# A change to a kernel

A Trainium2 kernel in Tile for eight cores. Each change is traced through the code before it is run; then its result is given, and at the end why.

## The inputs

From the reference program:

~~~python
D_MODEL = 2048
BATCH = 1
SEQ = 256
DEPTH = 1
CTX_LEN = 256
GRID_W = 64
RW_HEAD = 64
RW_WIDTH = D_MODEL // 2
RW_HEADS = RW_WIDTH // RW_HEAD
DECAY_LORA = 64
AAA_LORA = 64
CONV_W = 3
GN_EPS = 64e-5
MLA_HEADS = 8
QK_NOPE = 128
QK_ROPE = 64
QK_DIM = QK_NOPE + QK_ROPE
V_HEAD = 128
MLA_WIDTH = MLA_HEADS * V_HEAD
Q_LORA = 512
KV_LORA = 256
ROPE_BASE = 10000.0
Q_BLOCK = 128
EPS = 1e-6
IN_WIDTHS = (3 * RW_WIDTH,
             RW_WIDTH,
             2 * DECAY_LORA,
             2 * AAA_LORA,
             Q_LORA,
             KV_LORA,
             QK_ROPE,
             MLA_WIDTH,
             2 * D_MODEL)
IN_WIDTH = sum(IN_WIDTHS)
kernel_name = "hybrid_rwkv7_mla_prefix_dit_block"
f32 = jnp.float32
_drawn_inputs = setup_float32
def setup_float32(seed: int = 0) -> dict:
    key = jax.random.key(0)
    ks = iter(jax.random.split(key, 32))
    nrm = lambda shape, s: jax.random.normal(next(ks), shape, f32) * s
    D = D_MODEL
    conv_centre = jnp.array([0.0, 1.0, 0.0], f32)[None, :, None]
    return {
        "x": nrm((BATCH, SEQ, D), 1.0),
        "c": nrm((BATCH, D), 1.0),
        "ctx": nrm((BATCH, CTX_LEN, D), 1.0),
        "c_ctx": nrm((D,), 1.0),
        "norm_w": 1.0 + nrm((DEPTH, D), 0.05),
        "w_mod": nrm((DEPTH, D, 3 * D), 0.5 * D ** -0.5),
        "b_mod": nrm((DEPTH, 3 * D), 0.01),
        "w_in": nrm((DEPTH, D, IN_WIDTH), D ** -0.5),
        "conv_rkv": conv_centre + nrm((DEPTH, CONV_W, 3 * RW_WIDTH), 0.2),
        "w0": jax.random.uniform(next(ks), (DEPTH, 2, RW_WIDTH), f32, -4.0, 1.0),
        "w_decay_up": nrm((DEPTH, 2, DECAY_LORA, RW_WIDTH), 0.1 * DECAY_LORA ** -0.5),
        "a0": nrm((DEPTH, 2, RW_WIDTH), 0.5),
        "w_a_up": nrm((DEPTH, 2, AAA_LORA, RW_WIDTH), 0.5 * AAA_LORA ** -0.5),
        "k_k": 0.85 + nrm((DEPTH, RW_WIDTH), 0.05),
        "k_a": 1.0 + nrm((DEPTH, RW_WIDTH), 0.05),
        "r_k": nrm((DEPTH, RW_HEADS, RW_HEAD), 0.1),
        "ln_x_w": 1.0 + nrm((DEPTH, RW_WIDTH), 0.05),
        "ln_x_b": nrm((DEPTH, RW_WIDTH), 0.01),
        "q_norm_w": 1.0 + nrm((DEPTH, Q_LORA), 0.05),
        "w_uq": nrm((DEPTH, Q_LORA, MLA_HEADS * QK_DIM), Q_LORA ** -0.5),
        "kv_norm_w": 1.0 + nrm((DEPTH, KV_LORA), 0.05),
        "w_ukv": nrm((DEPTH, KV_LORA, MLA_HEADS * (QK_NOPE + V_HEAD)), KV_LORA ** -0.5),
        "q_gain": 1.0 + nrm((DEPTH, QK_DIM), 0.05),
        "k_gain": 1.0 + nrm((DEPTH, QK_DIM), 0.05),
        "w_branch_rwkv": nrm((DEPTH, RW_WIDTH, D), RW_WIDTH ** -0.5),
        "w_branch_mla": nrm((DEPTH, MLA_WIDTH, D), MLA_WIDTH ** -0.5),
        "w_out": nrm((DEPTH, D, D), D ** -0.5),
    }
def setup_float32(seed=0):
    import zlib
    import numpy as np
    out = dict(_drawn_inputs(seed))
    spreads = {}
    factors = {'c_ctx': 2.721,
     'norm_w': 3.056,
     'b_mod': 6.903,
     'w_decay_up': 64.0,
     'k_k': 200.0,
     'k_a': 5.99,
     'ln_x_w': 189.801,
     'ln_x_b': 200.0,
     'q_norm_w': 33.243,
     'w_uq': 6.361,
     'kv_norm_w': 34.882,
     'q_gain': 34.015,
     'k_gain': 34.458}
    for name, (base, spread) in spreads.items():
        noise = np.random.default_rng([zlib.crc32(name.encode()), seed]).standard_normal(out[name].shape)
        drawn = base * np.exp(spread * noise) if base else spread * noise
        out[name] = __import__('jax').numpy.asarray(drawn.astype(out[name].dtype))
    for name, factor in factors.items():
        out[name] = (out[name] * factor).astype(out[name].dtype)
    return out
def setup_inputs():
    return {k: jnp.asarray(v).astype(jnp.bfloat16) for k, v in setup_float32(0).items()}
~~~

## The kernel

This version passes the check below. Parts that the changes do not touch are left out, as marked.

~~~python
import numpy as np
import ml_dtypes
import concourse.bass as bass
import concourse.tile as tile
from concourse import mybir
ALL = ("core_a", "core_b", "hbm")
DUMP = None
def input_shard_spec():
    return {
        "w0": (None, None, ALL),
        "w_decay_up": (None, None, None, ALL),
        "a0": (None, None, ALL),
# ... lines 13 to 37 left out
    bf = np.concatenate([c.astype(np.float32) for c in cols], 1).astype(ml_dtypes.bfloat16)
# ... lines 39 to 55 left out
def kernel(tc, ins, outs):
    nc = tc.nc
    bf = mybir.dt.bfloat16
# ... lines 59 to 61 left out
    OP = mybir.AluOpType
    V, A, G, T = nc.vector, nc.scalar, nc.gpsimd, nc.tensor
# ... lines 64 to 70 left out
    def rsqrt(pool, out, v, n, name, iters=2, eng=None):
# ... lines 72 to 91 left out
    def after(inst, other, sync=True):
# ... lines 93 to 102 left out
    pspool = tc.tile_pool(name="ps", bufs=1, space=bass.MemoryType.PSUM)
    ET = mybir.EngineType
    manual = tc.manual_schedule(engines={ET.PE, ET.DVE, ET.Activation})
    with cpool as cp, wpool as wp, mpool as mp, pspool as pp, manual:
        def ps(shape, dt=f32, tag="rw"):
            return pp.tile(shape, dt, tag=tag, bufs={"rw": 2, "rd": 2, "pj": 2, "ml": 2}[tag], name=tag)
# ... lines 109 to 112 left out
        A.dma_start(out=rowsA[0:16, :], in_=ins["c"][0].rearrange("(r f) -> r f", f=128))
        A.dma_start(out=rowsA[16:32, :], in_=ins["c_ctx"][:].rearrange("(r f) -> r f", f=128))
        cb = cp.tile([128, cb_np.shape[1]], bf, name="cb")
        cbt = nc.inline_tensor(cb_np, name="cbt")
        A.dma_start(out=cb[:], in_=cbt[:, :])
        cf = cp.tile([128, 128], f32, name="cf")
        A.dma_start(out=cf[:], in_=nc.inline_tensor(cf_np, name="cft")[:, :])
        identf = cf[:]
        ident, LE, LT, GE, GT, HB = [cb[:, i * 128:(i + 1) * 128] for i in range(6)]
        Ipk, I64, B2 = cb[:, 768:800], cb[:, 800:864], cb[:, 864:866]
# ... lines 123 to 145 left out
        G.dma_start(out=rowsN[9:25, :], in_=ins["norm_w"][0].rearrange("(r f) -> r f", f=128))
# ... lines 147 to 154 left out
        G.dma_start(out=rows8[2:6, :], in_=ins["q_norm_w"][0].rearrange("(r f) -> r f", f=128))
        G.dma_start(out=rows8[6:8, :], in_=ins["kv_norm_w"][0].rearrange("(r f) -> r f", f=128))
        G.dma_start(out=oneh[:], in_=cbt[0:8, bass.ds(pid, 1)])
# ... lines 158 to 165 left out
        DTb = cp.tile([128, 2, 8, 128], bf, name="DTb")
# ... lines 167 to 175 left out
        def wload(name, n, off, step, gate=None, tag=None, parts=2, free=0):
            t = wp.tile([128, 16, n], bf, name=name, tag=tag or name)
            m = 16 // parts
            for hf in range(parts):
                i = SP.dma_start(
                    out=t[:, m * hf:m * hf + m, :],
                    in_=w_in[:, m * hf:m * hf + m, bass.ds(pid * step + off, n)] if step
                    else w_in[:, m * hf:m * hf + m, off:off + n],
                )
                if gate is not None and hf >= free:
                    after(i, gate)
            return t
        pr = ps([128, 32], bf, "ml")
# ... lines 189 to 211 left out
            prb = ps([128, 256], f32, "ml")
# ... lines 213 to 221 left out
        def xtrans(b, gs=(0, 1)):
            for g in gs:
                pt = ps([128, 8, 128], bf, ("rw", "rd", "pj", "rw")[b])
                for k in range(8):
                    kt = 8 * g + k
# ... lines 227 to 239 left out
        pmod = ps([128, 4, 2], f32, "ml")
# ... lines 241 to 252 left out
            pwarm = ps([128, 512], f32, "ml")
# ... lines 254 to 268 left out
        prn = ps([128, 29], bf, "rd")
# ... lines 270 to 283 left out
        pr2 = ps([128, 7], bf, "ml")
        T.transpose(pr2[:], rowsB[:], cb[0:7, 0:7])
        psc = ps([128, 1], f32, "ml")
# ... lines 287 to 300 left out
        hT = mp.tile([128, 16, 512], bf, name="hT", tag="hT")
# ... lines 302 to 329 left out
        loA = mp.tile([128, 8, 512], bf, name="loA", tag="loA")
        pl = ps([128, 512], f32, "rw")
        puk = ps([128, 512], f32, "rd")
# ... lines 333 to 342 left out
        lp = late.__enter__()
        lastlo = V.tensor_scalar(lo[:, 256:512], pl[:, 256:512], scol[:], None, OP.mult)
        broadcast(loA[:, :, 256:512], lo[:, 256:512], "lorc")
# ... lines 346 to 351 left out
        after(G.memset(DTb[:], 0.0), lastlo)
# ... lines 353 to 361 left out
        A.copy(ub_k[:, 0, 2:258], puk[:, 0:256])
        A.activation(losq[:], pl[:], AF.Square)
        proj(puk, w_k, 1)
        plss = ps([128, 4], f32, "ml")
# ... lines 366 to 368 left out
        lssA = mp.tile([128, 8, 4], f32, name="lssA")
        lastls = V.tensor_copy(lss[:], plss[:])
        broadcast(lssA[:], lss[:], "lss")
        w_v = wload("w_v", 128, 2048, 128, lastlo)
        cm = cp.tile([128, 5, 2, 32], mybir.dt.uint8, name="cm")
        after(SP.dma_start(
            out=cm[:].rearrange("p a b c -> p (a b c)"), in_=nc.inline_tensor(cm_np, name="cmt")[:, :]
        ), lastls)
        wuq = wp.tile([128, 4, 192], bf, name="wuq")
# ... lines 378 to 385 stand in the diff
        rope = cp.tile([128, 2, 2, 64], f32, name="rope")
        after(SP.dma_start(
            out=rope[:].rearrange("p a b c -> p (a b c)"), in_=nc.inline_tensor(rope_np, name="ropet")[:, :]
        ), lastls)
        w_zr = wload("w_zr", 128, 3072, 128, lastls)
        gb = mp.tile([128, 256], bf, name="gb")
        after(SP.dma_start(out=gb[:], in_=bm[bass.ds(pid * 256 + 4096, 256)].partition_broadcast(128)), lastls)
        w_zm = wload("w_zm", 128, 5184, 128, lastls, tag="w_v")
        w_gm = wload("w_gm", 256, 8256, 256, lastls)
        w_gr = wload("w_gr", 256, 6208, 256, lastls)
        wbm = wp.tile([128, 8, 256], bf, name="wbm", tag="w_lo")
        after(SP.dma_start(out=wbm[:], in_=ins["w_branch_mla"][0].rearrange("(kt p) n -> p kt n", p=128)), lastls)
        wbr = wp.tile([128, 8, 256], bf, name="wbr", tag="w_k")
        after(SP.dma_start(out=wbr[:], in_=ins["w_branch_rwkv"][0].rearrange("(kt p) n -> p kt n", p=128)), lastls)
        wo = wp.tile([128, 16, 256], bf, name="wo")
        after(SP.dma_start(out=wo[:], in_=ins["w_out"][0].rearrange("(kt p) n -> p kt n", p=128)), lastls)
        wg = wp.tile([128, 16, 256], bf, name="wg")
        after(SP.dma_start(out=wg[:], in_=w_mod[:, :, bass.ds(pid * 256 + 4096, 256)]), lastls)
# ... lines 404 to 406 left out
        ), lastls)
# ... lines 408 to 411 left out
        G.tensor_scalar(kah[:, 1:2], ka_c, -0.5, 1.0, OP.mult, OP.add)
# ... lines 413 to 427 left out
        puv = ps([128, 512], f32, "pj")
        pws = []
        def warm2(n):
            pwarm = ps([128, 512], f32, "pj")
# ... lines 432 to 434 left out
            pw = ps([128, 2, 256], f32, "ml" if hb else "rw")
# ... lines 436 to 449 left out
        A.activation(twd[:, 0:256], loA[:, 0, 0:256], AF.Tanh)
        A.copy(ub_k[:, 1, 2:258], puk[:, 256:512])
        mk_pw(0)
        thas = [lp.tile([128, 512], bf, tag="tha", bufs=2, name="tha") for _ in range(2)]
        def mk_tha(c):
            cs = slice(256 * c, 256 * c + 256)
            pa = ps([128, 2, 256], f32, "rd")
            for d in range(2):
                T.matmul(pa[:, d, :], wau[:, d, :], loA[:, 1, cs], start=True, stop=True)
            for d in range(2):
                A.activation(thas[d][:, cs], pa[:, d, :], AF.Tanh, scale=0.5, bias=a0h[:, d:d + 1])
        pkf = conv(1, ub_k, 2, "rw")
        mk_tha(0)
        A.activation(ksq[:], pkf, AF.Square, scale=kk_c)
        mk_lw(0)
        V.tensor_scalar(kx[:], pkf, kk_c, None, OP.mult)
        A.activation(twd[:, 256:512], loA[:, 0, 256:512], AF.Tanh)
        warm2(2)
        pss = ps([128, 8], f32, "ml")
# ... lines 469 to 471 left out
        V.tensor_scalar(kss[:], pss[:], 1e-12, None, OP.add)
        rsqrt(mp, krs[:], kss[:], 8, "rk")
# ... lines 474 to 477 left out
        bet = lp.tile([128, 2, 512], bf, name="bet", tag="bet")
        KK = lp.tile([128, 2, 512], bf, name="KK", tag="KK")
        bh = lp.tile([128, 2, 512], bf, name="bh")
        Kh = lp.tile([128, 2, 512], bf, name="Kh")
        rho = lp.tile([128, 2, 256], bf, name="rho")
        kms = lp.tile([128, 2, 256], bf, name="kms")
# ... lines 484 to 489 stand in the diff
            pc = ps([128, 512], f32, ("rw", "rd", "ml")[i])
            for b in range(4):
                T.matmul(pc[:, b * 128:b * 128 + 128], lw[:, b, d, :], allm[d][i], start=True, stop=True)
            keep[d][0].append(pc)
        for d in range(2):
# ... lines 495 to 502 left out
            V.tensor_scalar(na[:], thas[d][:], -0.5, -0.5, OP.mult, OP.add)
# ... lines 504 to 507 left out
        pkb = ps([128, 512], f32, "ml")
# ... lines 509 to 513 left out
        V.tensor_tensor(kkn[:], kx[:], pkb[:], OP.mult)
        V.tensor_copy(kT[:], pkf)
        cum(1, 0)
# ... lines 517 to 522 stand in the diff
            A.activation(E1[:], pcs[0][:], AF.Exp)
            A.activation(E3[:], pcs[1][:], AF.Exp, scale=-1.0)
            V.tensor_tensor(bn[:], na[:], kkn[:], OP.mult)
            V.tensor_tensor(kap[:, d, :], kkn[:], E1[:], OP.mult)
            V.tensor_tensor(bet[:, d, :], bn[:], E3[:], OP.mult)
# ... lines 528 to 536 left out
        for d in range(2):
            pcs, E2, E4, bn, km, fm, E3 = keep[d][:7]
            G.tensor_scalar(fm[:], thas[d][:], kah[:, 0:1], kah[:, 1:2], OP.mult, OP.add)
            G.tensor_tensor(km[:], fm[:], kT[:], OP.mult)
            G.tensor_tensor(KK[:, d, :], km[:], E3[:], OP.mult)
        Rt = lp.tile([128, 2, 8, 128], bf, name="Rt", tag="Rt")
        bht = lp.tile([128, 8, 128], bf, name="bht", tag="thw", bufs=2)
        Kht = lp.tile([128, 8, 128], bf, name="Kht", tag="kap2")
        Vt = lp.tile([128, 4, 128], bf, name="Vt")
        NT = lp.tile([128, 2, 8, 128], bf, name="NT", tag="NT")
        AkT = lp.tile([128, 2, 8, 128], bf, name="AkT", tag="AkT")
        Bb = lp.tile([128, 2, 4, 128], bf, name="Bb", tag="lw")
        Bk = lp.tile([128, 2, 4, 128], bf, name="Bk", tag="thw", bufs=2)
        X = lp.tile([128, 2, 8, 32], bf, name="X")
        DT = lp.tile([128, 2, 8, 32], bf, name="DT")
        TR = lp.tile([128, 2, 8, 128], bf, name="TR")
        def tposes(src, tag="rw"):
# ... lines 554 to 558 left out
        def amat(dst, lhs, rhs, h, half, mask, tag, pool=False):
            pm = ps([128, 2, 2, 128], f32, tag)
# ... lines 561 to 581 left out
            px = ps([128, 8, 32], f32, "rd")
# ... lines 583 to 585 left out
        def st_dt(h):
            V.transpose(DT[:, h].rearrange("p s c -> p (s c)"), D[:, h].rearrange("p s c -> p (s c)"))
            for q in range(4):
                V.tensor_copy(
                    DTb[32 * q:32 * q + 32, h, :, 32 * q:32 * q + 32], DT[32 * q:32 * q + 32, h]
# ... lines 591 to 593 left out
        def st_px2(h):
            px = ps([128, 8, 32], f32, "rd")
            for s in range(8):
                T.matmul(px[:, s, :], DTb[:, h, s, :], X[:, h, s, :], start=True, stop=True)
            pxs[h] = px
        fills = []
        pur = ps([128, 512], f32, "pj")
        def f_r(part):
            return lambda: proj(pur, w_r, 0, range(4 * part, 4 * part + 4))
        def fill(n=1):
            for _ in range(n):
                if fills:
                    fills.pop(0)()
        def f_rt():
            ptk = tposes(kap)
            A.copy(Rt[:, :, :, 0:64], ptk[:].rearrange("p s (h c) -> p h s c", h=2))
        def f_vt():
            ptv = ps([128, 4, 128], bf, "rw")
            for b in range(4):
                T.transpose(ptv[:, b, :], vT[:, b * 128:b * 128 + 128], ident)
            A.copy(Vt[:], ptv[:])
        def f_ak(h, half):
            return lambda: amat(AkT, KK, kap, h, half, strict, "rw", True)
        def f_pak(h):
            def run():
                pak = ps([128, 8, 64], f32, "rw")
                for s in range(8):
                    T.matmul(
                        pak[:, s, :], AkT[:, h, s, :], Vt[:, s // 2, 64 * h:64 * h + 64], start=True, stop=True
# ... lines 623 to 672 stand in the diff
                for f in fs:
                    f()
            return run
        def evac_u(pu, ub, S):
            A.copy(ub[:, :, 2:258], pu.rearrange("p (s t) -> p s t", s=S))
        def f_vconv():
            st["pv"] = conv(2, ub_v, 2, "pj")
        def f_vT():
            A.copy(vT[:], st["pv"])
        def f_rc():
            evac_u(pur[:, 0:256], ub_r, 1)
        def f_rconv():
            st["pr"] = conv(0, ub_r, 1, "pj")
        def f_rT():
            A.copy(rT[:], st["pr"])
        Pd = [
            lp.tile([128, 8, 64], bf, tag="tha" if q < 2 else "na", bufs=2, name="Pd") for q in range(4)
        ]
        def mk_pd(E, q):
            return E.tensor_tensor(
                Pd[q][:], I64.unsqueeze(1).to_broadcast([128, 8, 64]),
# ... lines 694 to 702 left out
            def run():
                st_tp[name] = tposes(src, tag)
            return run
        def f_rt():
            ptk = tposes(kap)
            A.copy(Rt[:, :, :, 0:64], ptk[:].rearrange("p s (h c) -> p h s c", h=2))
        def f_bh(d):
            def run():
                V.tensor_tensor(bh[:, d, :], keep[d][3][:], keep[d][2][:], OP.mult)
            return run
        def f_bht():
            ptb = tposes(bh, "rw")
            A.copy(bht[:], ptb[:])
        def f_kht():
            ptK = tposes(Kh, "rw")
            A.copy(Kht[:], ptK[:])
        f_bh(0)()
        f_bh(1)()
        for h in range(2):
# ... lines 722 to 727 stand in the diff
        st_pred(0, 0)
        mk_pd(V, 0)
# ... lines 730 to 735 stand in the diff
                pm = ps([128, 2, 2, 128], f32, "rw")
                for b2 in range(2):
                    b = 2 * half + b2
                    for d in range(2):
                        T.matmul(
                            pm[:, b2, d, :], KK[64 * h:64 * h + 64, d, b * 128:b * 128 + 128],
                            kap[64 * h:64 * h + 64, d, b * 128:b * 128 + 128], start=True, stop=True,
                        )
                st["ak", h, half] = pm
            return run
        def ev_ak(h, half):
            def run():
                dv = AkT[:, h, 4 * half:4 * half + 4, :].rearrange("p (b d) c -> p b d c", d=2)
                mk = strict[:].unsqueeze(1).to_broadcast([128, 2, 2, 128])
                A.copy(dv, st["ak", h, half][:])
                pmask.append(G.tensor_tensor(dv, dv, mk, OP.mult))
            return run
        def pe_vt():
            st["vt"] = ps([128, 4, 128], bf, "rw")
            for b in range(4):
                T.transpose(st["vt"][:, b, :], vT[:, b * 128:b * 128 + 128], ident)
        def ev_vt():
            A.copy(Vt[:], st["vt"][:])
        def pe_pak(h):
            def run():
                st["pak"] = ps([128, 8, 64], f32, "rw")
                for s in range(8):
                    T.matmul(
                        st["pak"][:, s, :], AkT[:, h, s, :], Vt[:, s // 2, 64 * h:64 * h + 64],
                        start=True, stop=True,
                    )
            return run
        def ev_pak(h):
            return lambda: A.copy(Rt[:, h, :, 64:128], st["pak"][:])
        def pe_tp(name, src):
            def run():
                st[name] = tposes(src, "rw")
            return run
        def nop():
            pass
        slots = [
# ... lines 777 to 789 stand in the diff
            V.transpose(DT[:, h].rearrange("p s c -> p (s c)"), D[:, h].rearrange("p s c -> p (s c)"))
        def st_dtb(h):
            for q in range(4):
                V.tensor_copy(
                    DTb[32 * q:32 * q + 32, h, :, 32 * q:32 * q + 32], DT[32 * q:32 * q + 32, h]
# ... lines 795 to 813 left out
            sb[1]()
        st_dta(0)
        st_pred(1, 4)
# ... lines 817 to 824 stand in the diff
        prod = lp.tile([128, 256], bf, name="prod")
# ... lines 826 to 871 stand in the diff
        def f_qt():
            pq = ps([128, 4, 128], f32, "pj")
            for s in range(4):
                for h in range(2):
                    hh = slice(64 * h, 64 * h + 64)
                    T.matmul(pq[hh, s, :], TR[:, h, s, 0:64], Bb[:, h, s, :], start=True, stop=True)
            V.tensor_tensor(
                QT[:].rearrange("p (b d) t -> p b d t", d=2), pq[:].rearrange("p (b d) t -> p b d t", d=2),
                rho[:].rearrange("p d (b t) -> p b d t", t=128), OP.add,
            )
        py = []
        def f_intra(h):
            def run():
                py.append(ps([128, 256], f32, "rw"))
                hh = slice(64 * h, 64 * h + 64)
                for b in range(2):
                    for d in range(2):
                        s = 2 * b + d
                        o = py[h][hh, b * 128:b * 128 + 128]
                        T.matmul(o, Vt[:, b, hh], Bk[:, h, s, :], start=d == 0 and b == 0, stop=False)
                        T.matmul(o, TR[:, h, s, 64:128], Bb[:, h, s, :], start=False, stop=False)
            return run
        zs = {}
        def f_z(w, name, part):
            def run():
                if part == 0:
                    zs[name] = ps([128, 512], f32, "pj")
                proj(zs[name], w, 0, range(4 * part, 4 * part + 4))
                if part == 3:
                    pz = zs[name][:, 0:256]
                    th = lp.tile([128, 256], bf, name=name + "_th")
                    A.activation(th[:], pz, AF.Tanh, scale=0.5)
                    V.tensor_scalar(th[:], th[:], 0.5, 0.5, OP.mult, OP.add)
                    z = lp.tile([128, 256], bf, name=name + "_z")
                    V.tensor_tensor(z[:], th[:], pz, OP.mult)
                    zs[name] = z
# ... lines 908 to 910 left out
        def f_hc():
            pcf = ps([128, 256], f32, "pj")
            T.matmul(pcf[:], HB, prod[:], start=True, stop=True)
# ... lines 914 to 923 stand in the diff
        tmp = lp.tile([128, 2, 2, 64], f32, name="ropetmp", tag="E4", bufs=2)
        tm2 = lp.tile([128, 2, 2, 64], f32, name="ropetm2", tag="E4", bufs=2)
        qx = lp.tile([128, 2, 3, 128], bf, name="qx", tag="qraw")
        kx4 = lp.tile([128, 4, 4, 128], bf, name="kx4", tag="kvraw")
# ... lines 928 to 948 stand in the diff
        def f_qn():
            for b in range(2):
                V.scalar_tensor_tensor(
                    qn[:, b, :], qraw[:, b, :], rq[:, b:b + 1], gains[:, 0, :], OP.mult, OP.mult
                )
            for b in range(4):
                A.activation(vt2[:, b, :], kvraw[:, b, 128:256], AF.Copy, scale=rq[:, 2 + b:3 + b])
        def f_kn():
            for b in range(4):
                V.scalar_tensor_tensor(
                    kn[:, b, 0:128], kvraw[:, b, 0:128], rk2[:, 4 + b:5 + b], gains[:, 1, 0:128], OP.mult, OP.mult
                )
                V.scalar_tensor_tensor(
                    kn[:, b, 128:192], krr[:, b, :], rk2[:, b:b + 1], gains[:, 1, 128:192], OP.mult, OP.mult
                )
        def f_rope(i):
            src = (qn, kn)[i]
            def run():
                rot = src[:, 0:2, 128:192]
                rv = rot.rearrange("p b (a w f) -> p b a w f", a=2, w=2)
                tv = tmp[:, i].rearrange("p b (a w f) -> p b a w f", a=2, w=2)
                sv = rope[:, :, 1, :].rearrange("p b (a w f) -> p b a w f", a=2, w=2)
                for w in range(2):
                    G.tensor_tensor(tv[:, :, :, w, :], rv[:, :, :, 1 - w, :], sv[:, :, :, w, :], OP.mult)
                G.tensor_tensor(tm2[:, i], rot, rope[:, :, 0, :], OP.mult)
                G.tensor_tensor(rot, tm2[:, i], tmp[:, i], OP.add)
            return run
        def f_split(i):
            x4, src, n = ((qx, qn, 2), (kx4, kn, 4))[i]
            def run():
                if n == 4:
                    G.memset(kx4[:, :, 3, 64:128], 0.0)
                A.copy(x4[:, :, 0, :], src[:, :, 0:128])
                G.tensor_tensor(x4[:, :, 1, :], src[:, :, 0:128], x4[:, :, 0, :], OP.subtract)
                A.copy(x4[:, :, 2, 0:64], src[:, :, 128:192])
                lo_dst = x4[:, :, 2, 64:128] if n == 2 else x4[:, :, 3, 0:64]
                V.tensor_tensor(lo_dst, src[:, :, 128:192], x4[:, :, 2, 0:64], OP.subtract)
                if n == 4:
                    V.tensor_copy(kx4[:, :, 2, 64:128], kx4[:, :, 2, 0:64])
            return run
        def f_tq():
            ptq = ps([128, 6, 128], bf, "ml")
# ... lines 991 to 993 left out
        def f_tk(hb):
            def run():
                ptk4 = ps([128, 2, 4, 128], bf, "ml")
                for b2 in range(2):
                    for i in range(4):
                        T.transpose(ptk4[:, b2, i, :], kx4[:, 2 * hb + b2, i, :], ident)
                (A.copy if hb else V.tensor_copy)(
                    kT4[:].rearrange("p i b t -> p b i t")[:, 2 * hb:2 * hb + 2], ptk4[:]
                )
            return run
# ... lines 1004 to 1009 left out
                    att[b] = ps([128, 512], f32, "ml")
# ... lines 1011 to 1023 left out
            def run():
                P = lp.tile([128, 512], bf, tag="E3", bufs=2, name="P")
                sm = mp.tile([128, 1], f32, tag="sm", bufs=2, name="sm")
                A.activation(P[:], att[b][:], AF.Exp, bias=att["mx", b][:], scale=scale, accum_out=sm[:])
                V.reciprocal(sm[:], sm[:])
                V.tensor_scalar(P[:], P[:], sm[:], None, OP.mult)
                att["P", b] = P
            return run
        def f_pt(b):
            def run():
                ptp = ps([128, 4, 128], bf, "ml")
                for j in range(4):
                    T.transpose(ptp[:, j, :], att["P", b][:, j * 128:j * 128 + 128], ident)
                V.tensor_copy(PT[:, :, b * 128:b * 128 + 128], ptp[:])
# ... lines 1038 to 1040 left out
        def f_om():
            pom = ps([128, 256], f32, "ml")
            for j in range(4):
                T.matmul(pom[:], vt2[:, j, :], PT[:, j, :], start=j == 0, stop=j == 3)
            V.tensor_tensor(o_m[:], pom[:], zs["zm"][:], OP.mult)
            broadcast(omA[:], o_m[:], "oml")
        gates = lp.tile([128, 4, 256], bf, name="gates", tag="KK")
        pgs = {}
        def f_g(j, part):
            w = w_gr if j < 2 else w_gm
            def run():
                if part == 0:
                    pgs[j] = ps([128, 256], f32, "pj")
                for kt in range(4 * part, 4 * part + 4):
                    T.matmul(
                        pgs[j][:], w[:, kt, (j % 2) * 128:(j % 2) * 128 + 128], hT[:, kt, 0:256],
                        start=kt == 0, stop=kt == 15,
                    )
                if part == 3:
                    A.activation(gates[:, j, :], pgs[j][:], AF.Tanh, scale=0.5)
                    V.tensor_scalar(gates[:, j, :], gates[:, j, :], 0.5, 0.5, OP.mult, OP.add)
            return run
        gx = mp.tile([128, 256], f32, name="gx")
        def f_gx():
            pgm = ps([128, 256], f32, "pj")
            for kt in range(16):
                T.matmul(
# ... lines 1068 to 1090 stand in the diff
                    zs[name] = ps([128, 512], f32, "pj")
                proj(zs[name], w, 0, range(2 * part, 2 * part + 2))
                if part == 7:
                    pz = zs[name][:, 0:256]
                    th = lp.tile([128, 256], bf, name=name + "_th")
                    A.activation(th[:], pz, AF.Tanh, scale=0.5)
                    V.tensor_scalar(th[:], th[:], 0.5, 0.5, OP.mult, OP.add)
                    z = lp.tile([128, 256], bf, name=name + "_z")
                    V.tensor_tensor(z[:], th[:], pz, OP.mult)
                    zs[name] = z
            return run
        def f_gg(j, part):
            w = w_gr if j < 2 else w_gm
            def run():
                if part == 0:
                    pgs[j] = ps([128, 256], f32, "pj")
                for kt in range(2 * part, 2 * part + 2):
                    T.matmul(
                        pgs[j][:], w[:, kt, (j % 2) * 128:(j % 2) * 128 + 128], hT[:, kt, 0:256],
                        start=kt == 0, stop=kt == 15,
                    )
                if part == 7:
# ... lines 1113 to 1126 stand in the diff
        Z = lp.tile([128, 16, 2, 64], bf, name="Z", tag="Rt")
        orders = [
# ... lines 1129 to 1139 stand in the diff
                T.matmul(
                    py[h][64 * h:64 * h + 64, b * 128 + 32 * q:b * 128 + 32 * q + 32], zin(h, d, k),
                    QT[64 * h:64 * h + 64, 2 * b + d, 32 * q:32 * q + 32], start=False, stop=k == 15 and d == 1,
                )
        for k in range(1, 15):
# ... lines 1145 to 1157 stand in the diff
        inter(15, 0)
        inter(15, 1)
        fill(99)
        yb = lp.tile([128, 256], bf, name="yb")
        V.tensor_copy(yb[0:64, :], py[0][0:64, :])
        A.copy(yb[64:128, :], py[1][64:128, :])
        dump(yb[:], "y")
        pyc = ps([128, 256], f32, "rw")
        T.matmul(pyc[:], HC, yb[:], start=True, stop=True)
        ysq = lp.tile([128, 256], bf, name="ysq")
        A.activation(ysq[:], pyc[:], AF.Square)
        yc = lp.tile([128, 256], f32, name="yc", tag="E1", bufs=2)
        V.tensor_tensor(yc[:], pyc[:], Gc[:], OP.mult)
        pvr = ps([128, 4], f32, "rd")
# ... lines 1172 to 1178 left out
        pnb = ps([128, 256], f32, "rd")
# ... lines 1180 to 1186 left out
        V.tensor_tensor(o_r[:], yc[:], Hc[:], OP.add)
# ... lines 1188 to 1190 left out
        fill(99)
        mm = lp.tile([128, 2, 256], f32, name="mm", tag="bet")
        for j in range(2):
            pb = ps([128, 256], f32, "pj")
# ... lines 1195 to 1198 left out
        for b in range(2):
            ts = slice(128 * b, 128 * b + 128)
            mg = lp.tile([128, 2, 128], bf, name="mg", tag="kT" if b else "ksq")
            for j in range(2):
                pb = ps([128, 128], f32, "pj")
# ... lines 1204 to 1208 left out
            mgA = mp.tile([128, 8, 256], bf, name=f"mgA{b}", tag="hT" if b else "omA")
# ... lines 1210 to 1215 left out
            pf = ps([128, 256], f32, "rw")
# ... lines 1217 to 1225 left out
            finA = mp.tile([128, 8, 256], bf, name=f"finA{b}", tag="loA" if b else "orA")
# ... lines 1227 to 1231 left out
~~~

## The check

Each version is built for the chip and then run in the instruction-level simulator with its race detector on. The run must end, and the outputs must be finite and agree with the reference within bounds. A version can fail by a data race, a semaphore race, a deadlock, NaN or inf, wrong values, a read of memory that it has not written, or a refusal by the build. The simulator fills memory that was never written with NaN and refuses most reads of bytes that still belong to an earlier tile. Tile gives a tile its slot at its first write; tiles of one tag take their slots in the order in which the code first writes them, while other ready work may be reordered; a deadlock over slots is found when the kernel is built.

## Change 1, to the kernel above

~~~diff
--- before.py
+++ after.py
@@ -378,8 +378,8 @@
         wukv = wp.tile([128, 2, 256], bf, name="wukv")
         after(SP.dma_start(out=wuq[:], in_=ins["w_uq"][0].rearrange("(kt p) n -> p kt n", p=128)), lastls)
         after(SP.dma_start(out=wukv[:], in_=ins["w_ukv"][0].rearrange("(kt p) n -> p kt n", p=128)), lastls)
+        w_kr = wload("w_kr", 64, 5120, 0, lastls)
         w_r = wload("w_r", 128, 0, 128, lastls)
-        w_kr = wload("w_kr", 64, 5120, 0, lastls)
         gains = mp.tile([128, 2, 192], bf, name="gains")
         after(SP.dma_start(out=gains[:, 0, :], in_=ins["q_gain"][0].partition_broadcast(128)), lastls)
         after(SP.dma_start(out=gains[:, 1, :], in_=ins["k_gain"][0].partition_broadcast(128)), lastls)
@@ -484,6 +484,79 @@
         PC = lp.tile([128, 4, 4, 2], bf, name="PC")
         vT = lp.tile([128, 512], bf, name="vT")
         rT = lp.tile([128, 256], bf, name="rT")
+        lsum = mp.tile([128, 6], f32, name="lsum")
+        qraw = lp.tile([128, 2, 192], f32, name="qraw", tag="qraw")
+        kvraw = lp.tile([128, 4, 256], f32, name="kvraw", tag="kvraw")
+        krr = lp.tile([128, 4, 64], f32, name="krr")
+        scq = lp.tile([128, 192], bf, name="scq")
+        scr = lp.tile([128, 192], bf, name="scr")
+        sq = mp.tile([128, 10], f32, name="sq")
+        st = {}
+        def f_q(b):
+            def run():
+                if b == 0:
+                    st["q"] = ps([128, 2, 192], f32, "pj")
+                for i in range(4):
+                    T.matmul(
+                        st["q"][:, b, :], loA[:, 2 + i, b * 128:b * 128 + 128], wuq[:, i, :],
+                        start=i == 0, stop=i == 3,
+                    )
+                if b == 1:
+                    A.copy(qraw[:], st["q"][:])
+            return run
+        def f_kv(b):
+            def run():
+                if b % 2 == 0:
+                    st["kv"] = ps([128, 2, 256], f32, "pj")
+                for i in range(2):
+                    T.matmul(
+                        st["kv"][:, b % 2, :], loA[:, 6 + i, b * 128:b * 128 + 128],
+                        wukv[:, i, :], start=i == 0, stop=i == 1,
+                    )
+                if b % 2:
+                    A.copy(kvraw[:, b - 1:b + 1, :], st["kv"][:])
+            return run
+        def f_kr(b):
+            def run():
+                if b == 0:
+                    st["kr"] = ps([128, 4, 64], f32, "ml")
+                for kt in range(16):
+                    T.matmul(
+                        st["kr"][:, b, :], hT[:, kt, b * 128:b * 128 + 128], w_kr[:, kt, :],
+                        start=kt == 0, stop=kt == 15,
+                    )
+                if b == 3:
+                    A.copy(krr[:], st["kr"][:])
+            return run
+        vq = mp.tile([128, 6], f32, name="vq")
+        rq = mp.tile([128, 6], f32, name="rq")
+        vk = mp.tile([128, 4], f32, name="vk")
+        rk2 = mp.tile([128, 8], f32, name="rk2")
+        def f_lsum():
+            V.reduce_sum(
+                lsum[:, 0:2], lssA[:, 2:6, 0:2].rearrange("p r b -> p b r"), axis=mybir.AxisListType.X
+            )
+            V.tensor_tensor(lsum[:, 2:6], lssA[:, 6, :], lssA[:, 7, :], OP.add)
+        def f_sqa(*idx):
+            def run():
+                for i in idx:
+                    if i < 2:
+                        A.activation(scr[:], qraw[:, i, :], AF.Square, accum_out=sq[:, i:i + 1])
+                    elif i < 6:
+                        A.activation(scr[:, 0:128], kvraw[:, i - 2, 0:128], AF.Square, accum_out=sq[:, i:i + 1])
+                    else:
+                        A.activation(scr[:, 0:64], krr[:, i - 6, :], AF.Square, accum_out=sq[:, i:i + 1])
+            return run
+        def f_rq():
+            V.tensor_scalar(vq[:, 0:2], lsum[:, 0:2], 1e-6 / 512, 1e-12, OP.mult, OP.add)
+            V.scalar_tensor_tensor(vq[:, 0:2], sq[:, 0:2], 1.0 / 192, vq[:, 0:2], OP.mult, OP.add)
+            V.tensor_scalar(vq[:, 2:6], lsum[:, 2:6], 1.0 / 256, 1e-6, OP.mult, OP.add)
+            rsqrt(mp, rq[:], vq[:], 6, "rq", eng=G)
+        def f_vk():
+            G.tensor_tensor(vk[:], rq[:, 2:6], rq[:, 2:6], OP.mult)
+            G.tensor_tensor(vk[:], vk[:], sq[:, 2:6], OP.mult)
+            G.tensor_tensor(vk[:], vk[:], sq[:, 6:10], OP.add)
+            G.tensor_scalar(vk[:], vk[:], 1.0 / 192, 1e-6, OP.mult, OP.add)
         keep = []
         allm = ((LT, LE, GT), (GT, GE, LT))
         def cum(d, i):
@@ -517,6 +590,8 @@
         cum(1, 1)
         cum(0, 2)
         cum(1, 2)
+        f_q(0)()
+        f_q(1)()
         proj(puv, w_v, 0, range(6, 16))
         for d in range(2):
             pcs, E2, E4, bn, km, fm, E3, E1, na = keep[d]
@@ -623,50 +698,6 @@
                     )
                 A.copy(Rt[:, h, :, 64:128], pak[:])
             return run
-        lsum = mp.tile([128, 6], f32, name="lsum")
-        qraw = lp.tile([128, 2, 192], f32, name="qraw", tag="qraw")
-        kvraw = lp.tile([128, 4, 256], f32, name="kvraw", tag="kvraw")
-        krr = lp.tile([128, 4, 64], f32, name="krr")
-        scq = lp.tile([128, 192], bf, name="scq")
-        scr = lp.tile([128, 192], bf, name="scr")
-        sq = mp.tile([128, 10], f32, name="sq")
-        st = {}
-        def f_q(b):
-            def run():
-                if b == 0:
-                    st["q"] = ps([128, 2, 192], f32, "ml")
-                for i in range(4):
-                    T.matmul(
-                        st["q"][:, b, :], loA[:, 2 + i, b * 128:b * 128 + 128], wuq[:, i, :],
-                        start=i == 0, stop=i == 3,
-                    )
-                if b == 1:
-                    A.copy(qraw[:], st["q"][:])
-            return run
-        def f_kv(b):
-            def run():
-                if b % 2 == 0:
-                    st["kv"] = ps([128, 2, 256], f32, "ml")
-                for i in range(2):
-                    T.matmul(
-                        st["kv"][:, b % 2, :], loA[:, 6 + i, b * 128:b * 128 + 128],
-                        wukv[:, i, :], start=i == 0, stop=i == 1,
-                    )
-                if b % 2:
-                    A.copy(kvraw[:, b - 1:b + 1, :], st["kv"][:])
-            return run
-        def f_kr(b):
-            def run():
-                if b == 0:
-                    st["kr"] = ps([128, 4, 64], f32, "ml")
-                for kt in range(16):
-                    T.matmul(
-                        st["kr"][:, b, :], hT[:, kt, b * 128:b * 128 + 128], w_kr[:, kt, :],
-                        start=kt == 0, stop=kt == 15,
-                    )
-                if b == 3:
-                    A.copy(krr[:], st["kr"][:])
-            return run
         pmask = []
         def f_seq(*fs):
             def run():
@@ -722,6 +753,9 @@
             amat(NT, bet, kap, h, 0, strict, "ml" if h else "rw")
             amat(NT, bet, kap, h, 1, strict, "ml" if h else "rw")
         f_rt()
+        f_kv(0)()
+        f_kv(1)()
+        f_sqa(0, 1)()
         proj(puv, w_v, 1, range(0, 5))
         st_px1(0, 0)
         proj(puv, w_v, 1, range(5, 14))
@@ -730,6 +764,10 @@
         st_px1(1, 0)
         proj(puv, w_v, 1, range(14, 16))
         evac_u(puv[:], ub_v, 2)
+        f_lsum()
+        f_kv(2)()
+        f_kv(3)()
+        f_rq()
         st_pred(1, 0)
         def pe_ak(h, half):
             def run():
@@ -777,13 +815,12 @@
             (f_seq(pe_ak(0, 0), pe_ak(0, 1)), f_seq(ev_ak(0, 0), ev_ak(0, 1))),
             (f_vconv, f_vT),
             (f_seq(pe_ak(1, 0), pe_ak(1, 1)), f_seq(ev_ak(1, 0), ev_ak(1, 1))),
-            (f_seq(f_r(0), pe_vt), ev_vt),
-            (f_r(1), nop),
-            (f_seq(f_r(2), pe_tp("bht", bh)), lambda: A.copy(bht[:], st["bht"][:])),
-            (f_seq(f_r(3), pe_pak(0)), f_seq(ev_pak(0), f_rc)),
+            (f_seq(pe_vt, f_kr(0)), ev_vt),
+            (f_kr(1), nop),
+            (pe_tp("bht", bh), lambda: A.copy(bht[:], st["bht"][:])),
+            (f_seq(pe_pak(0), f_kr(2)), ev_pak(0)),
             (f_seq(pe_pak(1), pe_tp("kht", Kh)), f_seq(ev_pak(1), lambda: A.copy(Kht[:], st["kht"][:]))),
         ]
-        fills += [f_rconv, f_seq(f_rT, f_q(0), f_q(1)), f_kv(0), f_kv(1), f_kv(2), f_kv(3)]
         def st_x(h):
             A.copy(X[:, h], pxs[h][:])
         def st_dta(h):
@@ -817,8 +854,58 @@
         st_dtb(0)
         st_dta(1)
         st_dtb(1)
-        fill()
-        fill()
+        f_kr(3)()
+        f_sqa(2, 3, 4, 5)()
+        f_r(0)()
+        for h in range(2):
+            for half in range(2):
+                ptr = ps([128, 4, 128], f32, "rd" if h else "rw")
+                for s4 in range(4):
+                    s = 4 * half + s4
+                    T.matmul(ptr[:, s4, :], DTb[:, h, s, :], Rt[:, h, s, :], start=True, stop=True)
+                (V.tensor_copy if half == 0 else A.copy)(TR[:, h, 4 * half:4 * half + 4, :], ptr[:])
+        f_r(1)()
+        f_r(2)()
+        f_r(3)()
+        f_rc()
+        Mt = lp.tile([128, 4, 8, 64], bf, name="Mt", tag="NT")
+        Bh = lp.tile([128, 4, 8, 64], bf, name="Bh", tag="AkT")
+        def pe_m(q, half, tag):
+            pm = ps([128, 4, 64], f32, tag)
+            r = slice(32 * q, 32 * q + 32)
+            for h in range(2):
+                hh = slice(64 * h, 64 * h + 64)
+                for s4 in range(4):
+                    s = 4 * half + s4
+                    T.matmul(
+                        pm[hh, s4, :], TR[r, h, s, 0:64], bht[r, s, hh], start=True, stop=True,
+                        tile_position=(32 * q, 64 * h),
+                    )
+            V.tensor_tensor(
+                Mt[:, q, 4 * half:4 * half + 4], pm[:], Pd[q][:, 4 * half:4 * half + 4], OP.add
+            )
+        def pe_b(q, half, tag):
+            pb = ps([128, 4, 64], f32, tag)
+            r = slice(32 * q, 32 * q + 32)
+            for h in range(2):
+                hh = slice(64 * h, 64 * h + 64)
+                for s4 in range(4):
+                    s = 4 * half + s4
+                    T.matmul(
+                        pb[hh, s4, :], Kht[r, s, hh], Vt[r, s // 2, hh], start=True, stop=False,
+                        tile_position=(32 * q, 64 * h),
+                    )
+                    T.matmul(
+                        pb[hh, s4, :], bht[r, s, hh], TR[r, h, s, 64:128], start=False, stop=True,
+                        tile_position=(32 * q, 64 * h),
+                    )
+            A.copy(Bh[:, q, 4 * half:4 * half + 4], pb[:])
+        for q, tag in ((0, "rd"), (3, "rd"), (1, "pj"), (2, "rw")):
+            pe_b(q, 1, tag)
+        for q, tag in ((1, "ml"), (2, "ml"), (0, "rw"), (3, "rd")):
+            pe_m(q, 1, tag)
+        f_rconv()
+        f_rT()
         for d in range(2):
             G.tensor_tensor(rho[:, d, :], rT[:], keep[d][1][:], OP.mult)
         rkt = lp.tile([128, 256], bf, name="rkt")
@@ -826,46 +913,6 @@
         G.tensor_tensor(kms[:, 0, :], keep[0][4][:, 0:256], keep[1][4][:, 0:256], OP.add)
         G.tensor_scalar(rkt[:], rT[:], rk_c, None, OP.mult)
         G.tensor_tensor(prod[:], rkt[:], kms[:, 0, :], OP.mult)
-        for h in range(2):
-            for half in range(2):
-                ptr = ps([128, 4, 128], f32, "rd" if h else "rw")
-                for s4 in range(4):
-                    s = 4 * half + s4
-                    T.matmul(ptr[:, s4, :], DTb[:, h, s, :], Rt[:, h, s, :], start=True, stop=True)
-                (V.tensor_copy if half == 0 else A.copy)(TR[:, h, 4 * half:4 * half + 4, :], ptr[:])
-        Mt = lp.tile([128, 4, 8, 64], bf, name="Mt", tag="NT")
-        Bh = lp.tile([128, 4, 8, 64], bf, name="Bh", tag="AkT")
-        pms, pbs = {}, {}
-        for q, tag in ((1, "rw"), (2, "rw"), (0, "ml"), (3, "ml")):
-            pms[q] = ps([128, 8, 64], f32, tag)
-            r = slice(32 * q, 32 * q + 32)
-            for h in range(2):
-                hh = slice(64 * h, 64 * h + 64)
-                for s in range(8):
-                    T.matmul(
-                        pms[q][hh, s, :], TR[r, h, s, 0:64], bht[r, s, hh], start=True, stop=True,
-                        tile_position=(32 * q, 64 * h),
-                    )
-            V.tensor_tensor(Mt[:, q, 4:8], pms[q][:, 4:8], Pd[q][:, 4:8], OP.add)
-        for q, tag in ((0, "rd"), (3, "rd"), (1, "pj"), (2, "pj")):
-            pbs[q] = ps([128, 8, 64], f32, tag)
-            r = slice(32 * q, 32 * q + 32)
-            for h in range(2):
-                hh = slice(64 * h, 64 * h + 64)
-                for s in range(8):
-                    T.matmul(
-                        pbs[q][hh, s, :], Kht[r, s, hh], Vt[r, s // 2, hh], start=True, stop=False,
-                        tile_position=(32 * q, 64 * h),
-                    )
-                    T.matmul(
-                        pbs[q][hh, s, :], bht[r, s, hh], TR[r, h, s, 64:128], start=False, stop=True,
-                        tile_position=(32 * q, 64 * h),
-                    )
-            A.copy(Bh[:, q, 4:8], pbs[q][:, 4:8])
-        for q in (1, 2, 0, 3):
-            V.tensor_tensor(Mt[:, q, 0:4], pms[q][:, 0:4], Pd[q][:, 0:4], OP.add)
-        for q in (0, 3, 1, 2):
-            A.copy(Bh[:, q, 0:4], pbs[q][:, 0:4])
         QT = lp.tile([128, 4, 128], bf, name="QT", tag="twd")
         def f_b(dst, lhs, h):
             return lambda: amat(dst, lhs, rho, h, 0, incl, "pj")
@@ -914,10 +961,6 @@
             V.tensor_tensor(Hc[:], pcf[:], vT[:, 0:256], OP.mult)
             V.scalar_tensor_tensor(Hc[:], Hc[:], lnb_c, zs["zr"][:], OP.add, OP.mult)
             V.tensor_scalar(Gc[:], zs["zr"][:], lnw_c, None, OP.mult)
-        vq = mp.tile([128, 6], f32, name="vq")
-        rq = mp.tile([128, 6], f32, name="rq")
-        vk = mp.tile([128, 4], f32, name="vk")
-        rk2 = mp.tile([128, 8], f32, name="rk2")
         qn = lp.tile([128, 2, 192], f32, name="qn")
         kn = lp.tile([128, 4, 192], f32, name="kn")
         vt2 = lp.tile([128, 4, 128], bf, name="vt2")
@@ -928,21 +971,6 @@
         qT4 = lp.tile([128, 2, 3, 128], bf, name="qT4")
         kT4 = lp.tile([128, 4, 4, 128], bf, name="kT4")
         PT = lp.tile([128, 4, 256], bf, name="PT")
-        def f_sq():
-            for b in range(2):
-                A.activation(scr[:], qraw[:, b, :], AF.Square, accum_out=sq[:, b:b + 1])
-            for b in range(4):
-                A.activation(scr[:, 0:128], kvraw[:, b, 0:128], AF.Square, accum_out=sq[:, 2 + b:3 + b])
-                A.activation(scr[:, 0:64], krr[:, b, :], AF.Square, accum_out=sq[:, 6 + b:7 + b])
-        def f_rq():
-            V.tensor_scalar(vq[:, 0:2], lsum[:, 0:2], 1e-6 / 512, 1e-12, OP.mult, OP.add)
-            V.scalar_tensor_tensor(vq[:, 0:2], sq[:, 0:2], 1.0 / 192, vq[:, 0:2], OP.mult, OP.add)
-            V.tensor_scalar(vq[:, 2:6], lsum[:, 2:6], 1.0 / 256, 1e-6, OP.mult, OP.add)
-            rsqrt(mp, rq[:], vq[:], 6, "rq", eng=G)
-            G.tensor_tensor(vk[:], rq[:, 2:6], rq[:, 2:6], OP.mult)
-            G.tensor_tensor(vk[:], vk[:], sq[:, 2:6], OP.mult)
-            G.tensor_tensor(vk[:], vk[:], sq[:, 6:10], OP.add)
-            G.tensor_scalar(vk[:], vk[:], 1.0 / 192, 1e-6, OP.mult, OP.add)
         def f_rk():
             rsqrt(mp, rk2[:, 0:4], vk[:], 4, "rk2", eng=G)
             G.tensor_tensor(rk2[:, 4:8], rk2[:, 0:4], rq[:, 2:6], OP.mult)
@@ -1068,23 +1096,8 @@
                     pgm[:], sc[:, kt, 0:1].to_broadcast([128, 128]), wg[:, kt, :], start=kt == 0, stop=kt == 15
                 )
             V.tensor_tensor(gx[:], pgm[:], gb[:], OP.add)
-        def f_lsum():
-            V.reduce_sum(
-                lsum[:, 0:2], lssA[:, 2:6, 0:2].rearrange("p r b -> p b r"), axis=mybir.AxisListType.X
-            )
-            V.tensor_tensor(lsum[:, 2:6], lssA[:, 6, :], lssA[:, 7, :], OP.add)
         def f_bp(dst, lhs, h):
             return lambda: amat(dst, lhs, rho, h, 0, incl, "pj", True)
-        def f_sqa(*idx):
-            def run():
-                for i in idx:
-                    if i < 2:
-                        A.activation(scr[:], qraw[:, i, :], AF.Square, accum_out=sq[:, i:i + 1])
-                    elif i < 6:
-                        A.activation(scr[:, 0:128], kvraw[:, i - 2, 0:128], AF.Square, accum_out=sq[:, i:i + 1])
-                    else:
-                        A.activation(scr[:, 0:64], krr[:, i - 6, :], AF.Square, accum_out=sq[:, i:i + 1])
-            return run
         def f_zz(w, name, part):
             def run():
                 if part == 0:
@@ -1113,14 +1126,18 @@
                     A.activation(gates[:, j, :], pgs[j][:], AF.Tanh, scale=0.5)
                     V.tensor_scalar(gates[:, j, :], gates[:, j, :], 0.5, 0.5, OP.mult, OP.add)
             return run
-        fill(99)
-        fills += [f_seq(f_b(Bb, bet, 0), f_lsum), f_seq(f_kr(0), f_sqa(0)), f_seq(f_b(Bb, bet, 1), f_sqa(1)), f_kr(1),
-                  f_seq(f_bp(Bk, KK, 0), f_sqa(2)), f_kr(2), f_seq(f_bp(Bk, KK, 1), f_sqa(3)), f_kr(3), f_qt, f_sqa(4, 5),
-                  f_intra(0), f_seq(f_intra(1), f_sqa(6, 7)), f_sqa(8, 9), f_rq]
-        fills += [f_zz(w_zr, "zr", i) for i in range(8)] + [f_rk, f_hc, f_qn]
-        fills += [f_zz(w_zm, "zm", i) for i in range(2)] + [f_kn, f_rope(0), f_rope(1)]
-        fills += [f_zz(w_zm, "zm", i) for i in range(2, 8)] + [f_split(0), f_split(1)]
-        fills += [f_gg(2, i) for i in range(8)] + [f_tq, f_tk(0), f_tk(1)]
+        def f_mx(q, tag):
+            return lambda: pe_m(q, 0, tag)
+        def f_bx(q, tag):
+            return lambda: pe_b(q, 0, tag)
+        fills += [f_mx(1, "ml"), f_mx(2, "ml"), f_bx(0, "pj"), f_bx(3, "pj"),
+                  f_seq(f_b(Bb, bet, 0), f_vk), f_b(Bb, bet, 1), f_seq(f_bp(Bk, KK, 0), f_rk), f_bp(Bk, KK, 1),
+                  f_mx(0, "ml"), f_bx(1, "ml"), f_mx(3, "ml"), f_bx(2, "ml"),
+                  f_qt, f_seq(f_intra(0), f_intra(1), f_qn), f_kn]
+        fills += [f_zz(w_zr, "zr", i) for i in range(4)] + [f_rope(0), f_rope(1)]
+        fills += [f_zz(w_zr, "zr", i) for i in range(4, 8)] + [f_hc, f_split(0), f_split(1)]
+        fills += [f_zz(w_zm, "zm", i) for i in range(8)]
+        fills += [f_tq, f_tk(0), f_tk(1)] + [f_gg(2, i) for i in range(8)]
         fills += [f_sc(0, 0), f_sc(0, 1), f_sc(0, 2), f_sm(0), f_sc(1, 0), f_sc(1, 1), f_sc(1, 2), f_sm(1)]
         fills += [f_gg(3, i) for i in range(8)] + [f_pt(0), f_pt(1), f_om]
         fills += [f_gg(j, i) for j in (0, 1) for i in range(8)]
@@ -1129,11 +1146,18 @@
             [(b, q) for b in (2, 3, 0, 1) for q in range(4)],
             [(b, q) for b in (3, 2, 1, 0) for q in (3, 2, 1, 0)],
         ]
+        Bf = Bh[:].rearrange("p q s c -> p (q s) c")
+        def bidx(d, k):
+            b, q = orders[d][k]
+            return 8 * q + 2 * b + d
+        def slot(d, k):
+            if k <= 1:
+                return d
+            return int(bidx(d, k - 1) > bidx(1 - d, k - 1))
         def zin(h, d, k):
             if k == 1:
-                b, q = orders[d][0]
-                return Bh[64 * h:64 * h + 64, q, 2 * b + d, :]
-            return Z[64 * h:64 * h + 64, k, d, :]
+                return Bf[64 * h:64 * h + 64, bidx(d, 0), :]
+            return Z[64 * h:64 * h + 64, k, slot(d, k), :]
         def inter(k, h):
             for d in range(2):
                 b, q = orders[d][k]
@@ -1145,13 +1169,21 @@
             for h in range(2):
                 hh = slice(64 * h, 64 * h + 64)
                 pz = ps([128, 2, 64], f32, "rd")
-                for d in range(2):
+                ii = sorted(bidx(d, k) for d in range(2))
+                bsl = Bf[hh, ii[0]:ii[1] + 1:ii[1] - ii[0], :]
+                if h == 1:
+                    for e in range(2):
+                        T.matmul(pz[hh, e, :], I64[hh, :], Bf[hh, ii[e], :], start=e == 0, stop=False)
+                for e in range(2):
+                    d = [d for d in range(2) if slot(d, k + 1) == e][0]
                     b, q = orders[d][k]
-                    T.matmul(pz[hh, d, :], I64[hh, :], Bh[hh, q, 2 * b + d, :], start=d == 0, stop=False)
-                for d in range(2):
-                    b, q = orders[d][k]
-                    T.matmul(pz[hh, d, :], Mt[hh, q, 2 * b + d, :], zin(h, d, k), start=False, stop=d == 1)
-                (V.tensor_copy if h == 0 else A.copy)(Z[hh, k + 1], pz[hh])
+                    T.matmul(
+                        pz[hh, e, :], Mt[hh, q, 2 * b + d, :], zin(h, d, k), start=h == 0 and e == 0, stop=e == 1
+                    )
+                if h == 0:
+                    V.tensor_tensor(Z[hh, k + 1], pz[hh], bsl, OP.add)
+                else:
+                    A.copy(Z[hh, k + 1], pz[hh])
                 if k >= 8:
                     inter(k, h)
                 fill()
~~~

### Trace

1. The hunks, in order.
   - Loads: `w_kr` is issued before `w_r` on the SP queue.
   - After `rT`: `lsum, qraw, kvraw, krr, scq, scr, sq, st, vq, rq, vk, rk2` and `f_q, f_kv, f_kr, f_lsum, f_sqa, f_rq` move up. `f_q`/`f_kv` go from PSUM tag "ml" to "pj". `f_rq` loses its four `vk` lines, which become `f_vk`.
   - After `cum(1, 2)`: `f_q(0)()`, `f_q(1)()`.
   - Old definitions are removed.
   - After `f_rt()`: `f_kv(0)`, `f_kv(1)`, `f_sqa(0, 1)`. After `evac_u(puv...)`: `f_lsum`, `f_kv(2)`, `f_kv(3)`, `f_rq`.
   - `slots`: `f_kr(0..2)` replace `f_r`; the `fills +=` line goes.
   - After `st_dtb(1)`: `f_kr(3)`, `f_sqa(2, 3, 4, 5)`, `f_r(0)`, the TR block, `f_r(1..3)`, `f_rc`, and `pe_m`/`pe_b` in half-bank tiles with half 1 run at once. Then `f_rconv`, `f_rT`.
   - Old Mt/Bh block, `f_sq` and old `f_rq` are removed.
   - New `fills` lists with `f_mx`, `f_bx`, `f_vk`, `f_rk`.
   - Chain: `Bf`, `bidx`, `slot`, a new `zin`, and an add on VectorE for h = 0.

2. Loads. `wload("w_kr", 64, 5120, 0, lastls)` has the same arguments in both places. Both loads keep the gate `lastls`, and the two tiles have their own default tags. Only the issue order changes. Closed.

3. `f_q` in "pj" (two slots). `puv` holds one slot through `proj(puv, w_v, 0, range(6, 16))` and until `evac_u(puv[:], ub_v, 2)`. Can `st["q"]` get the other? The earlier users are the `warm2` tiles, and nothing printed holds one open. `A.copy(qraw[:], st["q"][:])` follows at b = 1 and frees it; `f_kv(0)` takes it next, freed by `A.copy(kvraw[:, 0:2, :], ...)`. `f_kv(2)` comes after the `puv` evacuation. `pur` is first written only in `f_r(0)`, after the slots loop. No cycle appears in "pj".

4. Accumulation bits in `st["q"]`. For b = 0 the group i = 0..3 completes before b = 1 issues `start`. The Trainium skill's PSUM page says a first matmul clears bits and not data over the bank, so the finished half keeps its values. The same holds for `kv`, and for `kr` with four groups of 16. Size of `kr`: 4*64*4 = 1024 bytes, within one bank.

5. `st["kr"]` in "ml" stays open from `f_kr(0)` in the slots until `A.copy(krr[:], st["kr"][:])` in `f_kr(3)`. Does something need two "ml" slots meanwhile? The slot entries use "rw" for `pe_tp` and `pe_vt`, "pj" for `f_vconv`, and `st_px2` uses "rd". The body of the slots loop is left out, so it rests on the printed lines. After `f_kr(3)`, `pe_m(1, 1, "ml")` and `pe_m(2, 1, "ml")` fit once the copy is done; the copy stands earlier on ScalarE than any copy that could wait on them. No deadlock is shown.

6. The sums of squares. The routine is
   `if i < 2: ... qraw ... elif i < 6: ... kvraw[:, i - 2, 0:128] ... else: ... krr[:, i - 6, :] ... accum_out=sq[:, i:i + 1]`.
   Columns 0, 1 come from q, 2 to 5 from kv, 6 to 9 from krr. Who writes each column in the new version?
   - `f_sqa(0, 1)()` writes 0 and 1.
   - `f_sqa(2, 3, 4, 5)()` writes 2, 3, 4, 5.
   - The old `fills` carried `f_seq(f_intra(1), f_sqa(6, 7))` and `f_sqa(8, 9)`. That list is deleted.
   - The new `fills` contain `f_mx, f_bx, f_b, f_vk, f_bp, f_rk, f_qt, f_intra, f_qn, f_kn, f_zz, f_rope, f_hc, f_split, f_tq, f_tk, f_gg, f_sc, f_sm, f_pt, f_om`, with no `f_sqa`.
   - The new `slots` contain `f_kr(0..2)` and no `f_sqa`; `f_kr` itself ends in `A.copy(krr[:], ...)` only.
   
   Could an unprinted line call it? Unprinted lines are the same in both versions. The old `f_sqa` was defined only after `f_bp`, late in the kernel, and the old `f_sq` no longer exists, so no unchanged line ahead of that could be using them. No printed writer of `sq[:, 6:10]` remains.

7. Who reads those columns? `f_vk`: `G.tensor_tensor(vk[:], vk[:], sq[:, 6:10], OP.add)`. It runs through `f_seq(f_b(Bb, bet, 0), f_vk)`, the fifth fill, at k = 3, h = 0. `sq` is `mp.tile([128, 10], f32, name="sq")` with its own tag, so no earlier use of that name has filled columns 6 to 9. Tile orders the read against writers that exist; here none exists for those bytes. The simulator's memory there is NaN or another tile's leftovers. From `vk` the value goes on to `rsqrt(mp, rk2[:, 0:4], vk[:], 4, "rk2", eng=G)` and `kn`, so all of K would be spoiled. This is a fault on every schedule.

8. Other operands of the moved statistics. `f_rq` reads `sq[:, 0:2]`, written by `f_sqa(0, 1)` before it, and `lsum`, written by `f_lsum` before it. `f_vk` reads `rq[:, 2:6]` from `f_rq`. `f_rk` runs at the seventh fill, `f_qn` at the fourteenth, `f_kn` at the fifteenth. These have writers.

9. `pe_m`/`pe_b` first halves. Half 1 gives s = 4..7, thus b = 2, 3. For k = 1..7 `orders` holds b = 2 or 3 in both directions, so `Mt` and `Bh` half 1 suffice. Half 0 is needed from k = 8. Fills done by then: 7 * 2 = 14, and the last of the half-0 fills, `f_bx(2, "ml")`, is the twelfth. `f_qt` is the thirteenth and `f_seq(f_intra(0), f_intra(1), f_qn)` the fourteenth, in time for `inter(8, 0)`. `py` then holds both "rw" slots; the next printed "rw" user, `pyc`, comes after the chain. This closes.

10. `pe_b` pairs start and stop per (h, s4) back to back, so a later `start` in the bank clears only finished groups. One tile serves one row group q, so two row tiles do not share a bank within it. Closed.

11. The chain. At k = 1, d = 0 has (2, 1): bidx = 8 + 4 = 12; d = 1 has (3, 2): bidx = 16 + 6 + 1 = 23. `ii = [12, 23]`, slice `12:24:11` picks 12 and 23. `slot(0, 2) = 0`, `slot(1, 2) = 1`. At k = 14, d = 0 has (1, 2): 18; d = 1 has (0, 1): 9; so slot(0, 15) = 1, slot(1, 15) = 0, and `zin(h, d, 15)` uses the same `slot`. The parity of d keeps the two indices distinct, so the step is never 0.

12. `V.tensor_tensor(Z[hh, k + 1], pz[hh], bsl, OP.add)` for h = 0 has one PSUM input and one SBUF input at partition 0, which the Trainium skill's PSUM page permits (at most one tensor from PSUM). For h = 0 the e = 0 matmul has `start`, and e = 1 finds its bits clear and overwrites. For h = 1 the identity matmuls open the group and the `Mt` matmuls add. Closed.

13. Weighing. The changes of banks, tags, chain order and the VectorE add hold on the printed lines. The missing `f_sqa(6..9)` does not: `sq[:, 6:10]` is read by `f_vk` with no write before it, on every schedule. NaN in the output would be the consequence; the first event is the read of unwritten memory. The forecast is a failure by a read of memory never written.

Verdict before the run: it reads memory that it has not written, or goes out of bounds (chance of passing: 3 in 100).

### Result

The version read memory that it had not written, or went out of bounds.

~~~text
concourse.bass_interp.WorkerFailure: Worker process crashed during simulation: 2 (exit code 1), 3 (exit code 1), 4 (exit code 1), 5 (exit code 1), 6 (exit code 1), 7 (exit code 1), 8 (exit code 1)
Worker 2 raised RuntimeError: Attempt to read data for sbuf tensor sq_724 (id: 109) accessed memory that's uninitialized
(The other workers' errors are in this exception's `raised`, and on stderr.)
~~~

## Trying a fix

Step 6 found this fault and step 7 its reader. The message's `sq_724` is the tile `sq`, whose columns 6 to 9 have no writer left before `f_vk` reads them. The repair squares `krr` right after `f_kr(3)()`, the first place where all four blocks exist.

~~~diff
--- before.py
+++ after.py
@@ -856,5 +856,5 @@
         st_dtb(1)
         f_kr(3)()
-        f_sqa(2, 3, 4, 5)()
+        f_sqa(2, 3, 4, 5, 6, 7, 8, 9)()
         f_r(0)()
         for h in range(2):
~~~

All ten columns of `sq` are written before the fills begin, and `krr` is copied by `f_kr(3)` earlier on ScalarE. No tile or slot is added; `scr` is reused on the same engine. The build already passed, so a slot deadlock is unlikely. What remains is a second fault that the early stop hid, such as a race or wrong values in the rewritten chain; the trace found none there. Chance of passing: 90 in 100.

The patched version passed the check.

The run confirms that giving columns 6 to 9 a writer after `f_kr(3)()` is enough for the check; the patched version was not run on a chip. The patch cures the fault and keeps the whole change. It gives up some freedom: four more squares stand on ScalarE ahead of the TR copies, where they could also stand later, for example after `f_rT()`, still before `f_vk`.

## Why change 1 failed

The rule comes from the message and the code: bytes that an add such as the one in `f_vk` reads must be written before it reads them, and Tile can order a read only after writers that exist. Before the change the old `fills` held the squares of `krr` ahead of `f_rq`, which then contained the `vk` lines. A chip would be harmed too (not run): by the code, leftover bytes would stand for the rope part of each key's sum of squares and scale both parts of `kn` through `rk2`.

The trace in hindsight. The forecast was right, and steps 6 and 7 decided it by listing the calls of `f_sqa` and matching them to the reader. Recounted, the fifth fill is k = 3, h = 0; 14 fills precede `inter(8, 0)`; the indices 12, 23, 18 and 9 and the slice `12:24:11` hold. Step 3 names only the `warm2` tiles as earlier "pj" users, but `xtrans` also takes "pj" for b = 2, which does not change its conclusion. Step 5 rested partly on the left-out body of the slots loop, and step 6 on left-out lines being the same in both versions. The patched version keeps the new tags, `Bf` slices and VectorE add and passed, so under the simulator the doubts of steps 3, 5, 9, 10, 11 and 12 are settled there, and no second fault showed.

To carry over. When a list of deferred calls is rewritten and a statistic is split into separately scheduled parts, list each column range that a reader takes and match it to a call that still writes it before that reader runs.
